# A change to a kernel

A Trainium2 kernel in raw Bass. Each change is traced through the code before it is run; then its result is given, and at the end why.

## The inputs

From the reference program:

~~~python
D_MODEL = 1024
BATCH = 1
SEQ = 1024
DEPTH = 2
DEC_BATCH = 1
DEC_SEQ = 64
PAST_LEN = 2048
CHUNK = 64
N_EVEN = (DEPTH + 1) // 2
N_ODD = DEPTH // 2
EPS = 1e-6
A_HEADS = 16
A_KV_HEADS = 4
A_HEAD_DIM = 64
A_GROUP = A_HEADS // A_KV_HEADS
A_WIDTH = A_HEADS * A_HEAD_DIM
WINDOW = 128
WIN_CHUNKS = -(-WINDOW // CHUNK)
WIN_ROWS = WIN_CHUNKS * CHUNK
B_HEADS = 4
B_DK = 128
B_DV = 256
B_WIDTH = B_HEADS * B_DV
B_LOWRANK = 16
B_GATE_NORM = 16.0
C_WIDTH = 1536
C_BLOCKS = 8
C_BLOCK = C_WIDTH // C_BLOCKS
CONV_W = 4
LRU_C = 8.0
MIX_EVEN = A_WIDTH + B_WIDTH
SPLIT_EVEN = (A_WIDTH, A_KV_HEADS * A_HEAD_DIM, A_KV_HEADS * A_HEAD_DIM,
              B_HEADS * B_DK, B_HEADS * B_DK, B_WIDTH, B_LOWRANK, MIX_EVEN)
IN_EVEN = sum(SPLIT_EVEN)
IN_ODD = 2 * C_WIDTH
kernel_name = "hybrid_swa_gla_rglru_stream_step"
~~~

The reference program's inputs, by name, type and shape:

~~~text
x_prompt: float32 [1, 1024, 1024]
x_sample: float32 [1, 64, 1024]
cache_swa_k: float32 [1, 1, 128, 4, 64]
cache_swa_v: float32 [1, 1, 128, 4, 64]
state_gla: float32 [1, 1, 4, 128, 256]
cache_conv: float32 [1, 1, 3, 1536]
state_lru: float32 [1, 1, 1536]
norm_even: float32 [1, 1024]
w_in_even: float32 [1, 1024, 5648]
w_gate_lr: float32 [1, 16, 512]
b_gate_lr: float32 [1, 512]
sinks: float32 [1, 16]
gla_norm: float32 [1, 256]
w_out_even: float32 [1, 2048, 1024]
norm_odd: float32 [1, 1024]
w_in_odd: float32 [1, 1024, 3072]
conv_w: float32 [1, 4, 1536]
conv_b: float32 [1, 1536]
w_rg_a: float32 [1, 8, 192, 192]
b_rg_a: float32 [1, 1536]
w_rg_i: float32 [1, 8, 192, 192]
b_rg_i: float32 [1, 1536]
lru_lambda: float32 [1, 1536]
w_out_odd: float32 [1, 1536, 1024]
norm_final: float32 [1024]
~~~

## The kernel

This version passes the check below. Parts that the changes do not touch are left out, as marked.

~~~python
from contextlib import ExitStack
import numpy as np
import concourse.bass as bass
from concourse import mybir
F32 = mybir.dt.float32
F32R = mybir.dt.float32r
ALU = mybir.AluOpType
ACT = mybir.ActivationFunctionType
AX = mybir.AxisListType
P = 128
DM = 1024
SEQ, DEC = 1024, 64
LIVE = SEQ + DEC
NCH = 3
CW = 364
TOK = NCH * CW
KD = DM // P
EPS = 1e-6
CHUNK = 64
NCK = LIVE // CHUNK
A_HEADS, A_KV, A_DIM = 16, 4, 64
# ... lines 22 to 27 left out
MIX = 16
OFF_Q, OFF_K, OFF_V, OFF_BQ, OFF_BK, OFF_BV, OFF_LR, OFF_G = 0, 1024, 1280, 1536, 2048, 2560, 3584, 3600
PIECE = 1024
PC_LR, PC_K, PC_V = 0, 1, 3
PC_A, A_PCS = 5, 4
PC_B0 = PC_A + A_KV * A_PCS
PC_B, B_PCS = PC_B0 + 2, 6
PC_OE = PC_B + B_HEADS * B_PCS - 2
PC_C, C_PCS = PC_OE + 2 * KD, 9
# ... lines 37 to 43 stand in the diff
USE_OE = (USE_B[0] + 3 * B_HEADS - 2, USE_B[1] + 3 * B_HEADS - 1)
USE_C = (USE_OE[0] + 4, USE_OE[1] + 4)
USE_OO = (USE_C[0] + 24, USE_C[1] + 24)
VC_N = (0, 8, 16)
VC_BLR = 24
VC_GN = 28
# ... lines 50 to 52 left out
VC_ALL = VC_C + KC * VB
# ... lines 54 to 56 left out
NT = 9
# ... lines 58 to 61 left out
ARENA = 14400
def one(t, k):
    return t[bass.ds(k, 1)].rearrange("a p n -> p (a n)")
def slot(t, k, a=0, b=None):
    return t[:, bass.ds(k, 1), a:t.shape[2] if b is None else b].rearrange("p a n -> p (a n)")
# ... lines 67 to 70 left out
def tile_rows(t):
    return DEC if t == NT - 1 else P
def build_program(nc, xT, weights, vecs_d, consts_d, wlr_d, kc_d, vc_d, sg_d,
# ... lines 74 to 77 left out
    with ctx:
        at_byte = [32 * -(-nc.sbuf_base // 32)]
        def sb(name, shape, dt=F32, at=None):
            size = 4 * int(np.prod(shape[1:]))
            if at is None:
                at = at_byte[0]
                at_byte[0] += 32 * -(-size // 32)
            return nc.alloc_sbuf_tensor_at(name, shape, dt, offset=at)
        def sem(name):
            return ctx.enter_context(nc.semaphore(name))
        H = sb("H", [P, MIX, TOK], F32R)
        y_at = at_byte[0]
        Y = sb("Y", [P, MIX, TOK])
        Yr = sb("Yr", [P, MIX, TOK], F32R, at=y_at)
        raw = sb("raw", [P, 2, PIECE])
        w_hi = sb("w_hi", [P, 2, PIECE], F32R)
        w_lo = sb("w_lo", [P, 2, PIECE], F32R)
        vecs = sb("vecs", [P, VC_ALL])
        consts = sb("consts", [P, CC_ALL])
        ones = sb("ones", [P, P])[:, :]
        wlr_cur = sb("wlr_cur", [P, P])
        rT = sb("rT", [P, NT])
# ... lines 100 to 109 left out
        arena = sb("arena", [P, ARENA])
        ur = sb("ur", [P, 2, 3, TOK], F32R, at=arena_at)
        def part(at, *shape):
            n = int(np.prod(shape))
            assert at + n <= ARENA
            v = arena[:, at:at + n]
            if len(shape) == 2:
                return v.rearrange("p (a b) -> p a b", a=shape[0])
            if len(shape) == 3:
                return v.rearrange("p (a b c) -> p a b c", a=shape[0], b=shape[1])
            return v
        X = part(0, KD, TOK)
        sq = part(KD * TOK, TOK)
        res = part(9 * TOK, 2, TOK)
# ... lines 124 to 131 stand in the diff
        Ssb = part(4616, 3, HEADS, 2 * P)
        PT = part(7688, 2, 2, 4 * P)
        bt = part(9736, 2, HEADS, 2 * P)
        V = Y[:, 8:11, :].rearrange("p a n -> p (a n)")[:, 0:2560].rearrange("p (a n) -> p a n", a=10)
        gt = Y[:, 12, :]
        gz = Y[:, 13, :]
        kT = Y[:, 14:16, :]
        q_of = [kT, q_at, kT, q_at]
        E = part(0, TOK)
        Ei = part(TOK, TOK)
        qg = part(2 * TOK, TOK)
        kg = part(3 * TOK, TOK)
        kd = part(4 * TOK, TOK)
        sq2 = part(2 * TOK, 2, TOK)
        gs = part(5 * TOK, 2, TOK)
        tb = part(7 * TOK, 2, TOK)
        Vb = part(7 * TOK, NT, 256)
        o0 = 7 * TOK + NT * 256
        kdT = part(o0, 2, P)
        aT = part(o0 + 512, 2, P)
        St = part(o0 + 768, 3, 256)
        Sst = part(o0 + 1536, 256)
        qs, ks = gs[:, 0, :], gs[:, 1, :]
        elast = part(o0 + 1792, NCK)
        qf = part(o0 + 1792 + NCK, NCK)
        kf = part(o0 + 1792 + 2 * NCK, NCK)
# ... lines 158 to 162 left out
        U = Y[:, 12:15, :]
        cgz = Y[:, 15, :]
        ps = ctx.enter_context(nc.psum_tensor("ps", [P, 8, 512], F32))
        sets = [ps[:, 0:3, :], ps[:, 3:6, :]]
        def chunks(ap):
            return ap.rearrange("p (c n) -> p c n", c=NCH)
        def setv(s):
            return sets[s][:, :, 0:CW]
# ... lines 171 to 175 left out
        w_in = [sem("w_in0"), sem("w_in1")]
        x_in = [sem(f"x_in{b}") for b in range(KD)]
        vecs_in, consts_in, wlr_in, vcache_in = sem("vecs_in"), sem("consts_in"), sem("wlr_in"), sem("vcache_in")
        k_all_in, kz_in, gstate_in = sem("k_all_in"), [sem("kz_in0"), sem("kz_in1")], sem("gstate_in")
        res_in = [sem("res_in0"), sem("res_in1")]
        x1_saved, k_saved, v_saved, gla_saved = sem("x1_saved"), sem("k_saved"), sem("v_saved"), sem("gla_saved")
        small_saved, y_saved = sem("small_saved"), sem("y_saved")
        ones_set, w_hi_done, w_split = sem("ones_set"), sem("w_hi_done"), sem("w_split")
        half_done, piece_done = sem("half_done"), sem("piece_done")
        drained = [sem("drained0"), sem("drained1")]
        acc_zero, sq_done, acc_done, ssq_done = sem("acc_zero"), sem("sq_done"), sem("acc_done"), sem("ssq_done")
        ms_done, std_done, rt_done, diag_done = sem("ms_done"), sem("std_done"), sem("rt_done"), sem("diag_done")
# ... lines 188 to 193 stand in the diff
        sink_neg = sem("sink_neg")
        s_done, nm_done, ds_done = (sem(n) for n in ("s_done", "nm_done", "ds_done"))
        exp_done, den_done, rcp_done, p_done = sem("exp_done"), sem("den_done"), sem("rcp_done"), sem("p_done")
        pt_done, pt_free, o_done, o_free = sem("pt_done"), sem("pt_free"), sem("o_done"), sem("o_free")
        bias_ready, lora_done, z_act, z_sub, gc_done = (sem(n) for n in (
            "bias_ready", "lora_done", "z_act", "z_sub", "gc_done"))
        q_ready, k0_ready, q0_ready, ks_done, e_done, kd_done, s0_ready, b_gate = (sem(n) for n in (
            "q_ready", "k0_ready", "q0_ready", "ks_done", "e_done", "kd_done", "s0_ready", "b_gate"))
        el_done, y_zeroed = sem("el_done"), sem("y_zeroed")
        at_done, kdt_done, at_masked, kdT_done = (sem(n) for n in (
            "at_done", "kdt_done", "at_masked", "kdT_done"))
        tf_set, f_done = sem("tf_set"), sem("f_done")
        gds_done, s_upd, go_done, go_saved = sem("gds_done"), sem("s_upd"), sem("go_done"), sem("go_saved")
        sq2_done, sq2_added, gn_done, gn_std, gn_rstd, gs_done, bn_done, b_done = (sem(n) for n in (
            "sq2_done", "sq2_added", "gn_done", "gn_std", "gn_rstd", "gs_done", "bn_done", "b_done"))
        y_hi_done, y_lo_done = sem("y_hi_done"), sem("y_lo_done")
        lam_act, nsp_ready, cur_ready, xc_zeroed = (sem(n) for n in (
            "lam_act", "nsp_ready", "cur_ready", "xc_zeroed"))
        cv_step, cv_done, u_hi_done, u_lo_done, cvo_done = (sem(n) for n in (
            "cv_step", "cv_done", "u_hi_done", "u_lo_done", "cvo_done"))
        c_tanh, c_a, c_w, c_sqrt, c_iu, c_b, c_seam, c_scan, c_gy, c_y = (sem(n) for n in (
            "c_tanh", "c_a", "c_w", "c_sqrt", "c_iu", "c_b", "c_seam", "c_scan", "c_gy", "c_y"))
        def fill_part(g, slot):
            for n, sizes in enumerate(FILL if g < A_KV - 1 else FILL_LAST):
                if slot < len(sizes):
                    return n, sum(sizes[0:slot]), sum(sizes[0:slot + 1])
                slot -= len(sizes)
# ... lines 221 to 229 stand in the diff
            def load_run(first, last, order=None):
                if order is not None:
                    for n in range(first, last):
                        load(n // 2, n % 2, order(n))
                    return
                with sp.Fori(first // 2, last // 2) as i:
                    for s in range(2):
                        load(i, s, 2 * i + s)
            def queries_first(n):
                a, b = divmod(n - PC_A, A_PCS)
# ... lines 240 to 269 stand in the diff
        def _(pe):
            def project(s, kts, piece, rhs_hi, rhs_lo, st, first=True, last=True, at0=0, ready=None, half_end=3):
                for n, k in enumerate(kts):
                    if (at0 + n) % 4 == 0:
                        pe.wait_ge(w_split, 2 * piece + ((at0 + n) // 4 + 1))
                    if ready is not None:
                        pe.wait_ge(ready[0], ready[1] + k + 1)
                    w = slice((at0 + n) * P, (at0 + n + 1) * P)
                    for m, (lw, rx) in enumerate(((w_hi, rhs_hi), (w_lo, rhs_hi), (w_hi, rhs_lo))):
                        for c in range(NCH):
                            mm = pe.matmul(sets[st][:, c, 0:CW], lw[:, s, w], rx[:, k, c * CW:(c + 1) * CW],
                                           start=(first and n == 0 and m == 0),
                                           stop=(last and n == len(kts) - 1 and m == 2))
                    if at0 + n == half_end:
                        mm.then_inc(half_done, 1)
                return mm
            H_hi, H_lo = H[:, 0:KD, :], H[:, KD:2 * KD, :]
            K8 = range(KD)
# ... lines 288 to 303 stand in the diff
                    return
# ... lines 305 to 311 stand in the diff
                        if t == 0 and k % 2 == 0:
                            pe.wait_ge(w_split, 2 * piece + (k // 2 + 1))
                        wk = slice((k % 4) * 256, (k % 4) * 256 + 256)
                        s = 1 - k // 4
                        for n, (lx, rw) in enumerate(((H_hi, w_hi), (H_hi, w_lo), (H_lo, w_hi))):
                            mm = pe.matmul(ps[0:m, 6 + t % 2, 0:256], lx[:, k, t * P:t * P + m], rw[:, s, wk],
                                           start=(k == 0 and n == 0), stop=(k == KD - 1 and n == 2))
                        if t == NT - 1 and k % 2:
                            mm.then_inc((half_done, piece_done)[k // 2 % 2], 1)
                    if t < NT - 1 and ks[-1] == KD - 1:
                        mm.then_inc(v_done, 1)
# ... lines 323 to 328 stand in the diff
                    pe.wait_ge(v_free, base + t - 1)
# ... lines 330 to 356 stand in the diff
            pe.wait_ge(drained[1], USE_A1[1])
            def scores(U):
                g, t = divmod(U, NT)
                r = tile_rows(t)
                if t == 0:
                    pe.wait_ge(drained[0], USE_A1[0] + (4 * g - 2 if g else 0))
# ... lines 363 to 365 left out
                k0, k1, c0 = (SEQ, KW, 0) if t == NT - 1 else ((t - 1) * P, (t + 1) * P, 0)
                if t == 0:
                    k0, c0 = 0, P
                for b in range(2):
                    for j in range(2):
                        rows = slice(64 * j, 64 * j + 64)
                        mm = pe.matmul(ps[0:r, 3 + j, 2 * P * b + c0:2 * P * b + c0 + k1 - k0],
                                       q_of[g][rows, b, t * P:t * P + r], kz[rows, g % 2, k0:k1],
                                       start=True, stop=True)
                mm.then_inc(s_done, 1)
# ... lines 376 to 379 left out
            def transposes(U):
                t = U % NT
                r = tile_rows(t)
# ... lines 383 to 385 left out
                for kt, _, rows in key_tiles(t):
                    for j in range(2):
                        for b in range(2):
                            at = (2 * j + b) * P
                            mm = pe.transpose(ps[0:rows, 5 + kt, at:at + r],
                                              Ssb[0:r, U % 3, 2 * b + j, kt * P:kt * P + rows], ident[0:r, 0:r])
                mm.then_inc(pt_done, 1)
            def mix_values(U):
                g, t = divmod(U, NT)
                r = tile_rows(t)
# ... lines 396 to 398 left out
                tiles = key_tiles(t)
                for n, (kt, tile, rows) in enumerate(tiles):
                    for j in range(2):
                        mm = pe.matmul(by_head(ps[64 * j:64 * j + 64, 7, 0:2 * P])[:, :, 0:r],
                                       V[0:rows, tile, A_DIM * g:A_DIM * (g + 1)],
                                       by_head(PT[0:rows, U % 2, kt, 2 * P * j:2 * P * (j + 1)])[:, :, 0:r],
# ... lines 405 to 414 stand in the diff
                n, x0, x1 = fill_part(g, slot)
                piece = PC_A + A_PCS * (g + 1) + n
                if x0 == 0:
                    pe.wait_ge(drained[0], USE_A1[0] + 4 * g + n)
                for x in range(x0, x1):
                    k, m = x // 3, x % 3
                    if k % 4 == 0 and m == 0:
                        pe.wait_ge(w_split, 2 * piece + (k // 4 + 1))
                    lw, rx = ((w_hi, H_hi), (w_lo, H_hi), (w_hi, H_lo))[m]
                    for c in range(NCH):
                        mm = pe.matmul(sets[0][:, c, 0:CW], lw[:, 1 - n % 2, k * P:(k + 1) * P],
                                       rx[:, k, c * CW:(c + 1) * CW], start=(x == 0), stop=(x == 3 * KD - 1))
                    if (k, m) == (3, 2):
                        mm.then_inc(half_done, 1)
                if x1 == 3 * KD:
                    mm.then_inc(piece_done, 1)
# ... lines 431 to 443 left out
            pe.wait_ge(blr_ready, 1)
# ... lines 445 to 449 left out
            def gla_head(i, last):
# ... lines 451 to 456 left out
                pe.wait_ge(v_free, NT * (i + 2))
                T0 = NT * i
                def front(t):
# ... lines 460 to 463 left out
                    cols = slice(t * P, t * P + r)
                    mm = pe.matmul(ps[0:r, t % 2, 0:r], kg[:, cols], qg[:, cols], start=True, stop=True)
                    if r == P:
                        mm = pe.matmul(ps[0:CHUNK, t % 2, CHUNK:P], kd[:, t * P:t * P + CHUNK],
# ... lines 468 to 470 left out
                def back(t):
# ... lines 472 to 484 left out
                    for e in range(2):
                        cols = slice(e * P, (e + 1) * P)
# ... lines 487 to 491 left out
                        mm = pe.matmul(ps[:, 3 + t % 2, e * P:e * P + r], state, qs[:, t * P:t * P + r],
# ... lines 493 to 507 left out
                for c in range(NCH):
                    mm = pe.matmul(sets[1][:, c, 0:CW], ones, sq2[:, 0, c * CW:(c + 1) * CW], start=True, stop=True)
# ... lines 510 to 516 left out
            def out_projection(kt, base, use, ready, last_apart):
                def pair(i, first):
                    for half in range(2):
# ... lines 520 to 531 left out
                        else:
                            for s in range(2):
                                if s and not half:
                                    pe.wait_ge(drained[1], use[1] + i)
                                project(1 - s, range(half * kt, (half + 1) * kt), piece + s, H, Yr, s,
                                        first=not half, last=half == 1).then_inc(piece_done, 1)
# ... lines 538 to 540 left out
                for n in range(4 * last_apart):
# ... lines 542 to 544 left out
                    project(piece % 2, range(n % 2 * kt, (n % 2 + 1) * kt), piece, H, Yr, n // 2,
                            first=n % 2 == 0, last=n % 2 == 1).then_inc(piece_done, 1)
            def out_tile(s, kt, half, k, piece, ready):
                row = half * kt + k
                mm = project(1 - s, [row], piece, H, Yr, s, first=(row == 0), last=(row == 2 * kt - 1), at0=k,
                             ready=(y_lo_done, ready))
# ... lines 551 to 554 left out
            def first_blocks(piece):
                def terms(n, k, ms):
# ... lines 557 to 561 left out
                    for m in ms:
                        lw, rx = ((w_hi, H_hi), (w_lo, H_hi), (w_hi, H_lo))[m]
                        for c in range(NCH):
                            mm = pe.matmul(sets[n][:, c, 0:CW], lw[:, 1 - n, w], rx[:, k, c * CW:(c + 1) * CW],
# ... lines 566 to 586 left out
            def odd_group(i, p, first=False):
# ... lines 588 to 592 left out
                for n in range(2 if first else 0, 3):
                    pe.wait_ge(drained[n % 2], u[n % 2] + n // 2)
                    project((p + n + 1) % 2, K8, piece + n, H_hi, H_lo, n % 2).then_inc(piece_done, 1)
                for m in range(3):
                    kts = ((0, 1), (0, 1, 2), (1, 2))[m]
                    for n in range(2):
# ... lines 599 to 602 left out
                        project((p + 2 * m) % 2, kts, piece + 3 + 2 * m, U_hi, U_lo, v % 2, at0=4 * n,
                                half_end=None).then_inc(piece_done if n else half_done, 1)
                    v = c_use(m, 2)
                    in_block((p + 1 + 2 * m) % 2, v % 2, piece + 4 + 2 * m, u[v % 2] + v // 2)
            odd_group(0, 0, first=True)
            odd_group(0, 1)
            with pe.Fori(1, 2) as i:
# ... lines 610 to 612 left out
            sum_squares(2)
            broadcast(2, 2)
        @block.scalar
        def _(act):
            act.wait_ge(ones_set, 1)
            act.activation(lamt[:, 0:1], ones[:, 0:1], ACT.Square)
            act.dma_start(vecs[:, :], vecs_d).then_inc(vecs_in, 16)
            for b in range(1, KD):
                act.dma_start(X[:, b, :], xT[b]).then_inc(x_in[b], 16)
            act.dma_start(consts[:, :], consts_d).then_inc(consts_in, 16)
            def split_h(n, b):
                act.activation(H[:, b, :], X[:, b, :], ACT.Copy, scale=vecs[:, VC_N[n] + b:VC_N[n] + b + 1])\
                   .then_inc(h_hi_done, 1)
            def norm_roots(n):
                act.wait_ge(ms_done, n + 1)
                act.activation(rT[:, 0:NT - 1], rT[:, 0:NT - 1], ACT.Sqrt)
# ... lines 629 to 635 stand in the diff
                    act.activation(rb[:, SEQ:TOK], ps[:, 6, 0:TOK - SEQ], ACT.Copy).then_inc(rb_done, 1)
                    return
                act.activation(rb[:, SEQ:TOK], ps[:, bank, CW:CW + TOK - SEQ], ACT.Copy).then_inc(rb_done, 1)
            act.wait_ge(vecs_in, 16)
# ... lines 640 to 656 stand in the diff
                                  kT[:, b, c0:c1]).then_inc(done, 16)
            def load_keys(g):
                for j in range(2):
                    act.dma_start(kz[64 * j:64 * j + 64, g % 2, :], k_all[g]).then_inc(kz_in[g % 2], 16)
            def bias_table(g):
                for h in range(HEADS):
# ... lines 663 to 682 stand in the diff
            def gate_tanh_of(st, use):
                act.wait_ge(drained[st], use)
# ... lines 685 to 696 stand in the diff
                    act.activation(E, E, ACT.Exp, scale=-1.0).then_inc(z_act, 1)
# ... lines 698 to 704 stand in the diff
                r = tile_rows(t)
                c0, c1 = key_cols(t)
                for h in range(HEADS):
                    act.wait_ge(nm_done, HEADS * U + h + 1)
                    act.activation(Ssb[0:r, r3, h, c0:c1], Ssb[0:r, r3, h, c0:c1], ACT.Exp,
                                   bias=sm[0:r, r3, 0, h:h + 1], scale=-1.0, accum_out=sm[0:r, r3, 2, h:h + 1])
                act.wait_ge(ds_done, U + 1)
                act.activation(sm[0:r, r3, 3, :], sm[0:r, r3, 1, :], ACT.Exp).then_inc(exp_done, 1)
            def copy_pt(U):
                t = U % NT
                r = tile_rows(t)
# ... lines 716 to 718 left out
                for kt in range(1 if t == 0 else 0, 2):
                    rows = DEC if (kt, t) == (1, NT - 1) else P
                    last = act.activation(by_head(PT[0:rows, U % 2, kt, :])[:, :, 0:r],
                                          by_head(ps[0:rows, 5 + kt, :])[:, :, 0:r], ACT.Copy)
                last.then_inc(pt_free, 1)
            act.wait_ge(blr_ready, 1)
# ... lines 725 to 743 left out
            def decays(h):
                act.wait_ge(gc_done, h + 1)
                act.activation(Ei, E, ACT.Exp, scale=-1.0 / GATE_NORM).then_inc(e_done, 1)
# ... lines 747 to 847 left out
            def group(g, last):
# ... lines 849 to 857 left out
                for m in range(3):
# ... lines 859 to 862 left out
                    act.wait_ge(piece_done, piece + 4 + 2 * m)
# ... lines 864 to 870 left out
                    act.activation(aa, tr, ACT.Exp, bias=cur_n[:, m, 0:1], scale=cur_n[:, m, 0:1]).then_inc(c_a, 1)
# ... lines 872 to 875 left out
                    act.activation(sa, aa, ACT.Square).then_inc(c_a, 1)
                    act.wait_ge(c_w, G + m + 1)
                    act.activation(th, th, ACT.Sqrt).then_inc(c_sqrt, 1)
                    if last and m == 2:
                        act.wait_ge(piece_done, PC_OO)
# ... lines 881 to 884 left out
                    act.activation(gc, cgz, ACT.Tanh, scale=0.5).then_inc(c_tanh, 1)
            with act.Fori(0, KC // 3 - 1) as g:
                group(g, False)
            group(KC // 3 - 1, True)
            with act.Fori(2, KC - 1) as k:
# ... lines 890 to 896 left out
            norm_roots(2)
            for b in range(KD):
                act.wait_ge(xn_done, b + 1)
                act.dma_start(yT[b], X[:, b, :]).then_inc(y_saved, 16)
            act.wait_ge(y_saved, 16 * KD)
            act.wait_ge(small_saved, 32)
            act.wait_ge(gla_saved, 32 * B_HEADS)
            act.wait_ge(k_saved, 32)
# ... lines 905 to 911 stand in the diff
                dve.scalar_tensor_tensor(H[:, KD + b, :], X[:, b, :], vecs[:, VC_N[n] + b:VC_N[n] + b + 1],
                                         H[:, b, :].bitcast(F32), ALU.mult, ALU.subtract).then_inc(h_lo_done, 1)
            def norm_factors(n):
                mean_squares(n)
# ... lines 916 to 924 stand in the diff
                dve.wait_ge(std_done, n + 1)
                for r, c in parts:
                    mm = dve.reciprocal(rT[r, c], rT[r, c])
                mm.then_inc(rt_done, 1)
                dve.wait_ge(rt_done, n + 1)
                dve.tensor_tensor(diag, ident.rearrange("p (a n) -> p a n", a=1).to_broadcast([P, NT, P]),
# ... lines 931 to 945 stand in the diff
            dve.tensor_scalar(nsink[:, :], vecs[:, VC_SINK:VC_SINK + A_HEADS], -1.0, None, ALU.mult)\
# ... lines 947 to 957 stand in the diff
                    dve.wait_ge(gated, before)
                dve.tensor_tensor(chunks(gz), setv(st), chunks(rb), ALU.mult).then_inc(drained[st], 1)
            def gate(k):
                dve.wait_ge(gate_tanh, k + 1)
                dve.scalar_tensor_tensor(slot(Y, k), gt, 1.0, gz, ALU.add, ALU.mult).then_inc(gated, 1)
            def q_in(g, b, st, piece):
                dve.wait_ge(piece_done, piece + 1)
                dve.tensor_tensor(chunks(q_of[g][:, b, :]), setv(st), chunks(rb), ALU.mult).then_inc(drained[st], 1)
            def logits(U):
                g, t = divmod(U, NT)
                r3, r = U % 3, tile_rows(t)
# ... lines 969 to 974 left out
                for h in range(HEADS):
                    b, j = h // 2, h % 2
                    col = HEADS * g + h
                    dve.tensor_tensor_reduce(Ssb[0:r, r3, h, c0:c1], ps[0:r, 3 + j, 2 * P * b + c0:2 * P * b + c1],
                                             bt[0:r, g % 2, h, c0:c1], -float(A_DIM) ** -0.5, nsink[0:r, col:col + 1],
                                             ALU.add, ALU.min, accum_out=sm[0:r, r3, 0, h:h + 1]).then_inc(nm_done, 1)
# ... lines 981 to 1054 left out
            def log_gate(h, use):
# ... lines 1056 to 1059 left out
                for c in range(0, TOK, CHUNK):
                    e = min(c + CHUNK, TOK)
                    last = dve.tensor_tensor_scan(E[:, c:e], ones[:, 0:e - c], Ei[:, c:e], 0.0, ALU.mult, ALU.add)
# ... lines 1063 to 1096 left out
            def head(i, last):
# ... lines 1098 to 1152 left out
                def scale():
# ... lines 1154 to 1159 left out
                    for e in range(2):
                        y = slot(Y, 2 * i + 8 + e)
                        dve.wait_ge(bn_done, 2 * i + e + 1)
                        done = dve.scalar_tensor_tensor(y, y, 0.5, gs[:, e, :], ALU.mult, ALU.mult)
                    done.then_inc(b_done, 1)
                dve.wait_ge(sq2_done, i + 1)
                dve.tensor_tensor(sq2[:, 0, :], sq2[:, 0, :], sq2[:, 1, :], ALU.add).then_inc(sq2_added, 1)
# ... lines 1167 to 1169 left out
                if not last:
# ... lines 1171 to 1175 left out
                    dve.tensor_tensor(Ei, Ei, rb, ALU.mult).then_inc(es_done, 1)
                    dve.tensor_tensor(E, E, rb, ALU.mult).then_inc(es_done, 1)
                    dve.wait_ge(es_done, 2 * i + 2)
                    dve.wait_ge(piece_done, piece + 5)
                    dve.tensor_tensor(chunks(kg), setv(0), chunks(Ei), ALU.mult).then_inc(drained[0], 1)
# ... lines 1181 to 1183 left out
                    dve.wait_ge(piece_done, piece + 6)
                    dve.scalar_tensor_tensor(chunks(qg), setv(1), float(B_DK) ** -0.5, chunks(E), ALU.mult, ALU.mult)\
# ... lines 1186 to 1191 left out
                for k in range(MIX):
# ... lines 1193 to 1196 left out
                        root_inverse()
                    if k == 10:
                        scale()
                    split_mix(k)
            with dve.Fori(0, B_HEADS - 1) as i:
                head(i, False)
# ... lines 1203 to 1209 stand in the diff
                    dve.tensor_tensor(chunks(slot(X, 2 * i + s)), setv(s), chunks(res[:, s, :]), ALU.add)\
                       .then_inc(drained[s], 1)
                def square(i, s):
                    dve.wait_ge(sq_done, KD * n + 2 * i + s + 1)
                    dve.wait_ge(acc_done, KD * n + 2 * i + s)
                    dve.tensor_tensor(acc, acc, sq, ALU.add).then_inc(acc_done, 1)
                with dve.Fori(0, KD // 2 - 1) as i:
# ... lines 1217 to 1220 left out
            lv = vecs[:, VC_C:VC_ALL].rearrange("p (b n) -> p b n", n=VB)
# ... lines 1222 to 1225 left out
            dve.tensor_tensor(nsp[:, :, 0], nsp[:, :, 1], lamt[:, :], ALU.add).then_inc(nsp_ready, 1)
# ... lines 1227 to 1231 left out
            def last_pair_even(i, residual, square):
                residual(i, 0, PC_C - 2)
                square(i, 0)
                dve.wait_ge(piece_done, PC_C)
# ... lines 1236 to 1246 left out
            dve.wait_ge(h_lo_done, 2 * KD)
            dve.memset(xc, 0.0).then_inc(xc_zeroed, 1)
            dve.memset(Y[:, 0:KC, LIVE:TOK], 0.0).then_inc(xc_zeroed, 1)
            dve.wait_ge(xc_zeroed, 2)
            dve.wait_ge(rb_done, 2)
# ... lines 1252 to 1335 left out
            for b in range(KD):
                g = vecs[:, VC_N[2] + b:VC_N[2] + b + 1]
                for x, r in ((X[:, b, 0:SEQ], ps[:, 6:8, :].rearrange("p a n -> p (a n)")),
                             (X[:, b, SEQ:TOK], ps[:, 2, CW:CW + TOK - SEQ])):
                    done = dve.scalar_tensor_tensor(x, x, g, r, ALU.mult, ALU.mult)
                done.then_inc(xn_done, 1)
def kernel(**inputs):
# ... lines 1343 to 1345 left out
    w_in, w_oe = f["w_in_even"][0], f["w_out_even"][0]
# ... lines 1347 to 1373 left out
    for m in range(KD):
        for half in range(2):
            at = 4 * (m // 2) + 2 * half + m % 2
            columns(PC_OE + at, w_oe[half * 8 * P:(half + 1) * 8 * P], block_of(m * P))
            columns(PC_OO + at, w_oo[half * 6 * P:(half + 1) * 6 * P], block_of(m * P))
    for g in range(4):
# ... lines 1380 to 1383 left out
        for n, name in enumerate(("w_rg_a", "w_rg_i")):
# ... lines 1385 to 1388 left out
            for m, kts in enumerate(((0, 1), (0, 1, 2), (1, 2))):
                for x, kt in enumerate(kts):
                    at = 4 * n + x
# ... lines 1392 to 1395 left out
    vecs = np.zeros((P, VC_ALL), dt)
# ... lines 1397 to 1445 left out
~~~

## The check

Each version is built for the chip and then run in the instruction-level simulator with its race detector on. The run must end, and the outputs must be finite and agree with the reference within bounds. A version can fail by a data race, a semaphore race, a deadlock, NaN or inf, wrong values, a read of memory that it has not written, or a refusal by the build. The simulator fills memory that was never written with NaN and refuses most reads of bytes that still belong to an earlier tile.

## Change 1, to the kernel above

~~~diff
--- before.py
+++ after.py
@@ -37,7 +37,7 @@
 PC_OO = PC_C + 4 * C_PCS
 PIECES = PC_OO + 2 * KD + 1
 HALF = PIECE // 2
-USE_A = (2, 1)
+USE_A = (1, 1)
 USE_A1 = (USE_A[0] + 2, USE_A[1] + 2)
 USE_B0 = USE_A1[0] + 4 * (A_KV - 1)
 USE_B = (USE_B0 + 3, USE_A1[1])
@@ -124,8 +124,12 @@
         acc = part(ARENA - 2 * TOK, TOK)
         rb = part(ARENA - TOK, TOK)
         diag = part(9 * TOK, NT, P)
-        blr_raw = part(9 * TOK + NT * P, TOK)
-        blrT = part(ARENA - 2 * TOK, TOK)
+        blr_raw = part(9 * TOK + NT * P, CW)
+        blrT = part(ARENA - 2 * TOK, CW)
+        lr_raw = Y[:, 0, 0:PIECE].rearrange("p (k n) -> p k n", k=KD)
+        w_lr = Y[:, 5, 0:KD * 32].rearrange("p (k n) -> p k n", k=KD)
+        wk_hi, wk_lo = Yr[:, 1:3, 0:PIECE], Yr[:, 3:5, 0:PIECE]
+        sq_of = Y[:, 6:14, :]
         KW = SEQ + WIN + DEC
         q_at = part(0, 2, TOK)
         kz = part(2184, 2, KW)
@@ -188,6 +192,7 @@
         bc_done, rb_done, rt_init, xn_done = sem("bc_done"), sem("rb_done"), sem("rt_init"), sem("xn_done")
         h_hi_done, h_lo_done = sem("h_hi_done"), sem("h_lo_done")
         bc_rest, rb_main = sem("bc_rest"), sem("rb_main")
+        blr_copied, k_ready, lr_in = sem("blr_copied"), sem("k_ready"), sem("lr_in")
         v_done, v_free = sem("v_done"), sem("v_free")
         bt_ready, gate_tanh = sem("bt_ready"), sem("gate_tanh")
         gated, blr_ready, es_done = sem("gated"), sem("blr_ready"), sem("es_done")
@@ -221,9 +226,10 @@
         block = ctx.enter_context(nc.Block())
         @block.sync
         def _(sp):
-            sp.dma_start(raw[:, 0, :], weights[0]).then_inc(w_in[0], 16)
             sp.dma_start(X[:, 0, :], xT[0]).then_inc(x_in[0], 16)
+            sp.dma_start(lr_raw.rearrange("p k n -> p (k n)"), weights[0]).then_inc(lr_in, 16)
             sp.dma_start(raw[:, 1, :], weights[1]).then_inc(w_in[1], 16)
+            sp.dma_start(raw[:, 0, :], weights[2]).then_inc(w_in[0], 16)
             def load(i, s, piece):
                 sp.wait_ge(w_split, 4 * i + 2 * (s - 1))
                 sp.dma_start(raw[:, s, :], one(weights, piece)).then_inc(w_in[s], 16)
@@ -240,30 +246,41 @@
                 return PC_A + A_PCS * a + (b + 2) % A_PCS if 1 <= a < A_KV else n
             def by_block(end):
                 return lambda n: {end - 3: end - 2, end - 2: end - 3}.get(n, n)
-            load_run(2, PC_B0 + 1, queries_first)
+            load_run(3, PC_B0 + 1, queries_first)
             load_run(PC_B0 + 1, PC_C - 5)
             load_run(PC_C - 5, PC_C + 1, by_block(PC_C))
             load_run(PC_C + 1, PIECES)
         @block.gpsimd
         def _(pool):
-            def split(i, s, first):
-                pool.wait_ge(w_in[s], 16 * i + 16)
+            def split(i, s, first, hi=None, lo=None):
+                hi, lo = w_hi[:, s, :] if hi is None else hi, w_lo[:, s, :] if lo is None else lo
+                pool.wait_ge(w_in[s], 16 * i + 16 * s)
                 for h in range(2):
                     cols = slice(h * HALF, (h + 1) * HALF)
                     if not first:
                         pool.wait_ge((half_done, piece_done)[h], 2 * i + (s - 1))
-                    pool.tensor_tensor(w_hi[:, s, cols].rearrange("p (k n) -> p k n", n=P),
+                    pool.tensor_tensor(hi[:, cols].rearrange("p (k n) -> p k n", n=P),
                                        raw[:, s, cols].rearrange("p (k n) -> p k n", n=P), every_tile_ones,
                                        ALU.mult).then_inc(w_hi_done, 1)
-                    pool.wait_ge(w_hi_done, 4 * i + (2 * s + h + 1))
-                    pool.tensor_tensor(w_lo[:, s, cols], raw[:, s, cols], w_hi[:, s, cols].bitcast(F32),
+                    pool.wait_ge(w_hi_done, 4 * i + (2 * s + h - 1))
+                    pool.tensor_tensor(lo[:, cols], raw[:, s, cols], hi[:, cols].bitcast(F32),
                                        ALU.subtract).then_inc(w_split, 1)
             every_tile_ones = ones.rearrange("p (k n) -> p k n", k=1).to_broadcast([P, HALF // P, P])
             pool.memset(ones, 1.0).then_inc(ones_set, 1)
             pool.wait_ge(ones_set, 1)
-            for s in range(2):
-                split(0, s, True)
-            with pool.Fori(1, PIECES // 2) as i:
+            pool.wait_ge(vecs_in, 16)
+            pool.wait_ge(lr_in, 16)
+            for h in range(2):
+                ks = slice(4 * h, 4 * h + 4)
+                g = vecs[:, VC_N[0] + 4 * h:VC_N[0] + 4 * h + 4].rearrange("p (k n) -> p k n", n=1)
+                pool.tensor_tensor(w_lr[:, ks, :], lr_raw[:, ks, 0:32], g.to_broadcast([P, 4, 32]),
+                                   ALU.mult).then_inc(w_split, 1)
+            for piece in range(PC_K, PC_V):
+                n = piece - PC_K
+                split(piece // 2, piece % 2, True, wk_hi[:, n, :], wk_lo[:, n, :])
+            for piece in range(PC_V, PC_V + 3):
+                split(piece // 2, piece % 2, piece < PC_V + 2)
+            with pool.Fori(PC_V, PIECES // 2) as i:
                 for s in range(2):
                     split(i, s, False)
         @block.tensor
@@ -288,16 +305,16 @@
             def in_block(s, st, piece, before):
                 pe.wait_ge(drained[st], before)
                 project(s, K8, piece, H_hi, H_lo, st).then_inc(piece_done, 1)
-            def sum_squares(n):
+            def sum_squares(n, bank=7):
                 pe.wait_ge(acc_done, KD * (n + 1))
                 for t in range(NT):
                     m = TOK - SEQ if t == NT - 1 else P
-                    mm = pe.matmul(ps[0:m, 7, t:t + 1], acc[:, t * P:t * P + m], ones[:, 0:1], start=True, stop=True)
+                    mm = pe.matmul(ps[0:m, bank, t:t + 1], acc[:, t * P:t * P + m], ones[:, 0:1], start=True, stop=True)
                 mm.then_inc(ssq_done, 1)
-            def broadcast(n, bank):
+            def broadcast(n, bank, main=6):
                 pe.wait_ge(diag_done, n + 1)
                 for c in range(2):
-                    mm = pe.matmul(ps[:, 6 + c, :], ones, diag[:, 4 * c:4 * c + 4, :].rearrange("p t n -> p (t n)"),
+                    mm = pe.matmul(ps[:, main + c, :], ones, diag[:, 4 * c:4 * c + 4, :].rearrange("p t n -> p (t n)"),
                                    start=True, stop=True)
                 if bank is None:
                     mm.then_inc(bc_done, 1)
@@ -305,7 +322,7 @@
                 mm = pe.matmul(ps[:, bank, CW:CW + TOK - SEQ], ones, diag[:, NT - 1, 0:TOK - SEQ],
                                start=True, stop=True)
                 mm.then_inc(bc_done, 1)
-            def project_v(piece, base, between=None):
+            def project_v(piece, base, between=None, sums=None):
                 def v_tile(t, ks):
                     m = TOK - SEQ if t == NT - 1 else P
                     for k in ks:
@@ -323,6 +340,8 @@
                 for half in range(2):
                     for t in range(2):
                         v_tile(t, range(4 * half, 4 * half + 4))
+                if sums:
+                    sums()
                 for t in range(2, NT):
                     if between and t == 3:
                         between()
@@ -330,27 +349,40 @@
                     v_tile(t, K8)
             pe.wait_ge(ones_set, 1)
             def low_rank_input(k):
-                mm = project(0, [k], PC_LR, H_hi, H_lo, 0, first=(k == 0), last=(k == KD - 1), at0=k,
-                             ready=(h_lo_done, 0))
-                if k == KD - 1:
-                    mm.then_inc(piece_done, 1)
-            for k in range(3):
+                pe.wait_ge(x_in[k], 16)
+                if k % 4 == 0:
+                    pe.wait_ge(w_split, k // 4 + 1)
+                for c in range(NCH):
+                    mm = pe.matmul(ps[32 * c:32 * c + 32, 6, 0:CW], w_lr[:, k, :], X[:, k, c * CW:(c + 1) * CW],
+                                   start=(k == 0), stop=(k == KD - 1))
+                if k % 4 == 3:
+                    mm.then_inc((half_done, piece_done)[k // 4], 1)
+            def keys(n, k, ms):
+                pe.wait_ge(w_split, 2 * (PC_K + n) + k // 4 + 1)
+                pe.wait_ge(h_hi_done, k + 1)
+                if 2 in ms:
+                    pe.wait_ge(h_lo_done, k + 1)
+                w = slice(k * P, (k + 1) * P)
+                for m in ms:
+                    lw, rx = ((wk_hi, H_hi), (wk_lo, H_hi), (wk_hi, H_lo))[m]
+                    for c in range(NCH):
+                        mm = pe.matmul(sets[1 - n][:, c, 0:CW], lw[:, n, w], rx[:, k, c * CW:(c + 1) * CW],
+                                       start=(k == 0 and m == 0), stop=(k == KD - 1 and m == 2))
+                if 2 in ms and k % 4 == 3:
+                    mm.then_inc((half_done, piece_done)[k // 4], 1)
+            for k in K8:
                 low_rank_input(k)
+                keys(0, k, (0, 1))
             for k in K8:
-                if k + 3 < KD:
-                    low_rank_input(k + 3)
-                b = project(1, [k], PC_K, H_hi, H_lo, 1, first=(k == 0), last=(k == KD - 1), at0=k)
-            b.then_inc(piece_done, 1)
-            pe.wait_ge(drained[0], 1)
-            for k in K8:
-                if k == 2:
-                    sum_squares(0)
-                if k == 6:
-                    broadcast(0, 5)
-                a = project(0, [k], PC_K + 1, H_hi, H_lo, 0, first=(k == 0), last=(k == KD - 1), at0=k)
-            a.then_inc(piece_done, 1)
-            pe.wait_ge(rb_done, 1)
-            project_v(PC_V, 0)
+                keys(1, k, (0, 1))
+            for n in range(2):
+                for k in K8:
+                    keys(n, k, (2,))
+            pe.wait_ge(blr_copied, 1)
+            def first_sums():
+                pe.wait_ge(drained[1], 1)
+                sum_squares(0, 3)
+            project_v(PC_V, 0, lambda: broadcast(0, 3, 4), first_sums)
             for n in range(A_PCS):
                 in_block(1 - n % 2, n % 2, PC_A + n, USE_A[n % 2] + n // 2)
             pe.wait_ge(v_free, NT)
@@ -405,10 +437,11 @@
                                        start=(n == 0), stop=(n == len(tiles) - 1))
                 mm.then_inc(o_done, 1)
             def low_rank(h, before):
-                pe.wait_ge(wlr_in, 16 * h + 16)
+                pe.wait_ge(wlr_in, 48 * h + 48)
                 pe.wait_ge(drained[0], before)
                 for c in range(NCH):
-                    mm = pe.matmul(sets[0][:, c, 0:CW], wlr_cur[:, :], blrT[:, c * CW:(c + 1) * CW],
+                    rows = slice(32 * c, 32 * c + 32)
+                    mm = pe.matmul(sets[0][:, c, 0:CW], wlr_cur[rows, :], blrT[rows, :],
                                    start=True, stop=True)
                 mm.then_inc(lora_done, 1)
             def fill(g, slot):
@@ -629,7 +662,8 @@
                 act.activation(rT[0:TOK - SEQ, NT - 1:NT], rT[0:TOK - SEQ, NT - 1:NT], ACT.Sqrt).then_inc(std_done, 1)
             def norm_copy(n, bank):
                 act.wait_ge(bc_done, n + 1)
-                main = act.activation(rb[:, 0:SEQ].rearrange("p (a n) -> p a n", a=2), ps[:, 6:8, :], ACT.Copy)
+                at = 6 if n else 4
+                main = act.activation(rb[:, 0:SEQ].rearrange("p (a n) -> p a n", a=2), ps[:, at:at + 2, :], ACT.Copy)
                 if bank is None:
                     main.then_inc(rb_main, 1)
                     act.wait_ge(bc_rest, 1)
@@ -640,17 +674,32 @@
             for b in range(KD):
                 act.wait_ge(x_in[b], 16)
                 split_h(0, b)
-                if b:
-                    act.wait_ge(acc_done, b)
-                act.activation(sq, X[:, b, :], ACT.Square).then_inc(sq_done, 1)
+            for b in range(KD):
+                act.activation(sq_of[:, b, :], X[:, b, :], ACT.Square).then_inc(sq_done, 1)
             act.dma_start(k_all[:, :, SEQ:SEQ + WIN], kc_d).then_inc(k_all_in, 16)
+            act.wait_ge(piece_done, PC_LR + 1)
+            act.activation(blr_raw[0:96, :], ps[0:96, 6, 0:CW], ACT.Copy).then_inc(blr_copied, 1)
+            act.wait_ge(piece_done, PC_K + 1)
+            act.activation(chunks(kT[:, 0, :]), setv(1), ACT.Copy).then_inc(drained[1], 1)
+            norm_roots(0)
+            def first_values(t):
+                r = tile_rows(t)
+                if t < NT - 1:
+                    act.wait_ge(v_done, t + 1)
+                else:
+                    act.wait_ge(piece_done, PC_V + 2)
+                act.activation(V[0:r, t if t < 8 else 9, :], ps[0:r, 6 + t % 2, 0:256], ACT.Copy,
+                               scale=rT[0:r, t:t + 1]).then_inc(v_free, 1)
+            act.wait_ge(acc_done, KD)
             act.dma_start(V[:, 8, :], vc_d).then_inc(vcache_in, 16)
-            act.wait_ge(piece_done, PC_LR + 1)
-            act.activation(chunks(blr_raw), setv(0), ACT.Copy).then_inc(drained[0], 1)
-            norm_roots(0)
-            norm_copy(0, 5)
+            act.wait_ge(rt_done, 1)
+            for t in range(2):
+                first_values(t)
+            norm_copy(0, 3)
+            for t in range(2, 4):
+                first_values(t)
             for b in range(2):
-                act.wait_ge(drained[1 - b], b + 1)
+                act.wait_ge(*((k_ready, 1), (drained[0], 1))[b])
                 for dst, c0, c1, d0, done in ((k_all, 0, SEQ, 0, k_all_in), (k_all, SEQ, LIVE, SEQ + WIN, k_all_in),
                                               (k_out, SEQ - WIN, LIVE, 0, k_saved)):
                     act.dma_start(dst[2 * b:2 * b + 2, :, d0:d0 + c1 - c0].rearrange("g d n -> (g d) n"),
@@ -663,20 +712,13 @@
                     col = CC_SLOPE + HEADS * g + h
                     last = act.activation(bt[:, g % 2, h, :], dist, ACT.Copy, scale=consts[:, col:col + 1])
                 last.then_inc(bt_ready, 1)
+            for t in range(4, NT):
+                first_values(t)
             act.wait_ge(k_all_in, 80)
             act.wait_ge(h_lo_done, KD)
             act.wait_ge(acc_done, KD)
             load_keys(0)
             load_keys(1)
-            act.wait_ge(rt_done, 1)
-            for t in range(NT):
-                r = tile_rows(t)
-                if t < NT - 1:
-                    act.wait_ge(v_done, t + 1)
-                else:
-                    act.wait_ge(piece_done, PC_V + 2)
-                act.activation(V[0:r, t if t < 8 else 9, :], ps[0:r, 6 + t % 2, 0:256], ACT.Copy,
-                               scale=rT[0:r, t:t + 1]).then_inc(v_free, 1)
             act.wait_ge(v_free, NT)
             act.dma_start(v_out[0:P, :], V[:, 7, :]).then_inc(v_saved, 16)
             act.dma_start(v_out[P:P + DEC, :], V[0:DEC, 9, :]).then_inc(v_saved, 16)
@@ -685,12 +727,15 @@
                 act.activation(gt, gz, ACT.Tanh, scale=0.5).then_inc(gate_tanh, 1)
             for n in range(2):
                 gate_tanh_of(n, USE_A[n] + 1)
+            def load_low_rank(src):
+                for c in range(NCH):
+                    act.dma_start(wlr_cur[32 * c:32 * c + 32, :], src[0:32, :]).then_inc(wlr_in, 16)
             def gate_bias(h):
                 act.activation(cur_b[:, 0:1], vecs[:, bass.ds(VC_BLR + h, 1)], ACT.Copy).then_inc(bias_ready, 1)
             def log_gate(h, steps=range(3)):
                 if 0 in steps:
                     act.wait_ge(lora_done, h + 1)
-                    act.dma_start(wlr_cur[:, :], one(wlr_d, h + 1)).then_inc(wlr_in, 16)
+                    load_low_rank(one(wlr_d, h + 1))
                     act.activation(chunks(E), setv(0), ACT.Abs, bias=cur_b[:, 0:1]).then_inc(z_act, 1)
                 if 1 in steps:
                     act.wait_ge(z_act, 3 * h + 1)
@@ -698,7 +743,7 @@
                 if 2 in steps:
                     act.wait_ge(z_act, 3 * h + 2)
                     act.activation(E, E, ACT.Ln, bias=1.0).then_inc(z_act, 1)
-            act.dma_start(wlr_cur[:, :], wlr_d[0]).then_inc(wlr_in, 16)
+            load_low_rank(wlr_d[0])
             act.activation(cur_b[:, 0:1], vecs[:, VC_BLR:VC_BLR + 1], ACT.Copy).then_inc(bias_ready, 1)
             def exponents(U):
                 t, r3 = U % NT, U % 3
@@ -905,7 +950,6 @@
             act.wait_ge(v_saved, 32)
         @block.vector
         def _(dve):
-            dve.memset(acc, 0.0).then_inc(acc_zero, 1)
             dve.memset(rT[:, :], 1.0).then_inc(rt_init, 1)
             def split_h(n, b):
                 dve.wait_ge(h_hi_done, KD * n + b + 1)
@@ -916,9 +960,10 @@
                 inverse_roots(n)
             def mean_squares(n):
                 dve.wait_ge(ssq_done, n + 1)
+                bank = 7 if n else 3
                 parts = [(slice(0, P), slice(0, NT - 1)), (slice(0, TOK - SEQ), slice(NT - 1, NT))]
                 for r, c in parts:
-                    mm = dve.tensor_scalar(rT[r, c], ps[r, 7, c], 1.0 / DM, EPS, ALU.mult, ALU.add)
+                    mm = dve.tensor_scalar(rT[r, c], ps[r, bank, c], 1.0 / DM, EPS, ALU.mult, ALU.add)
                 mm.then_inc(ms_done, 1)
             def inverse_roots(n):
                 parts = [(slice(0, P), slice(0, NT - 1)), (slice(0, TOK - SEQ), slice(NT - 1, NT))]
@@ -931,15 +976,16 @@
                                   rT[:, :].rearrange("p (a n) -> p a n", n=1).to_broadcast([P, NT, P]),
                                   ALU.mult).then_inc(diag_done, 1)
             dve.wait_ge(ones_set, 1)
-            dve.wait_ge(acc_zero, 1)
             dve.wait_ge(rt_init, 1)
             dve.wait_ge(vecs_in, 16)
             for b in range(KD):
                 split_h(0, b)
-                if b:
-                    dve.wait_ge(acc_done, b)
+            dve.wait_ge(sq_done, 2)
+            dve.tensor_tensor(acc, sq_of[:, 0, :], sq_of[:, 1, :], ALU.add).then_inc(acc_done, 2)
+            for b in range(2, KD):
+                dve.wait_ge(acc_done, b)
                 dve.wait_ge(sq_done, b + 1)
-                dve.tensor_tensor(acc, acc, sq, ALU.add).then_inc(acc_done, 1)
+                dve.tensor_tensor(acc, acc, sq_of[:, b, :], ALU.add).then_inc(acc_done, 1)
             dve.wait_ge(consts_in, 16)
             norm_factors(0)
             dve.wait_ge(h_lo_done, KD)
@@ -947,11 +993,14 @@
                .then_inc(sink_neg, 1)
             dve.wait_ge(sink_neg, 1)
             dve.wait_ge(rb_done, 1)
-            dve.wait_ge(piece_done, PC_K + 1)
-            dve.tensor_tensor(chunks(kT[:, 0, :]), setv(1), chunks(rb), ALU.mult).then_inc(drained[1], 1)
             dve.wait_ge(piece_done, PC_K + 2)
             dve.tensor_tensor(chunks(kT[:, 1, :]), setv(0), chunks(rb), ALU.mult).then_inc(drained[0], 1)
-            dve.tensor_tensor(blrT, blr_raw, rb, ALU.mult).then_inc(blr_ready, 1)
+            dve.wait_ge(drained[0], 1)
+            dve.tensor_tensor(kT[:, 0, :], kT[:, 0, :], rb, ALU.mult).then_inc(k_ready, 1)
+            for c in range(NCH):
+                rows = slice(32 * c, 32 * c + 32)
+                done = dve.tensor_tensor(blrT[rows, :], blr_raw[rows, :], rb[rows, c * CW:(c + 1) * CW], ALU.mult)
+            done.then_inc(blr_ready, 1)
             def gate_in(st, piece, before):
                 dve.wait_ge(piece_done, piece + 1)
                 if before is not None:
@@ -1203,7 +1252,7 @@
             head(B_HEADS - 1, True)
             def out_residual(n, base, res_base, last_pair):
                 dve.memset(acc, 0.0).then_inc(acc_zero, 1)
-                dve.wait_ge(acc_zero, n + 1)
+                dve.wait_ge(acc_zero, n)
                 def residual(i, s, done=None):
                     dve.wait_ge(piece_done, base + 4 * i + s + 3 if done is None else done)
                     dve.wait_ge(res_in[s], 16 * (i + res_base + 1))
~~~

### Trace

**Step 1, the hunks in order.**
- `USE_A` becomes (1, 1); `USE_A1`, `USE_B0`, `USE_B` follow from it.
- `blr_raw` and `blrT` shrink to CW columns. New views in Y: `lr_raw` row 0, `w_lr` row 5, `wk_hi` rows 1-2, `wk_lo` rows 3-4, `sq_of` rows 6-13.
- New semaphores `blr_copied`, `k_ready`, `lr_in`.
- SP: weights[0] goes to `lr_raw`, weights[1] and [2] to raw slots 1 and 0; loads start at 3.
- Pool: scales `w_lr`, splits pieces 1 and 2 into `wk_*`, 3 to 5 statically, then loops from 3.
- PE: `sum_squares` and `broadcast` take banks; low rank goes to bank 6 on three quadrants; new `keys`; `project_v` gains hooks; `low_rank` contracts 32 rows.
- ACT: squares into `sq_of`, copies `blr_raw` and `kT[:, 0]`, values interleaved, three `wlr` DMAs per head.
- DVE: no first acc memset, bank 3 statistics, in-place key scaling, `blrT` by quadrant, `acc_zero` shifted.

**Step 2, piece counters.** Piece 0 no longer touches `w_in` or `w_hi_done`. Piece 1 (i=0, s=1) waits `16 * i + 16 * s` = 16, the first load of slot 1. Piece 2 waits 16 on slot 0; piece 3 waits 32. Piece 6 (i=3, s=0) waits 48, after loads 2, 4, 6.
`w_hi_done` for piece 1, h=0 is 1; for piece 6, h=0 it is 11, after ten increments from pieces 1 to 5. `w_split` still gets two from piece 0. SP load 3 waits 4, so piece 1 has left raw slot 1; load 4 waits 6, so piece 2 has left slot 0.

**Step 3, reuse of w_hi and w_lo.** Pieces 3 and 4 are first writers of slots 1 and 0. Piece 5 waits `half_done` and `piece_done` at 4. Increments are low rank (k=3, k=7), keys 0, keys 1, then piece 3 of V: four of each at the end of piece 3. `project_v` reads slot `1 - k // 4`, so piece 3 is slot 1. The counts meet. The last static piece is 5 and `Fori(PC_V, ...)` begins at piece 6, with none skipped.

**Step 4, low rank on PE.** `pe.matmul(ps[32 * c:32 * c + 32, 6, 0:CW], w_lr[:, k, :], X[:, k, ...])` puts three groups in one bank. Do their starts clear each other? The PSUM page of the Trainium skill makes clearing per bank and written quadrant; each has M=32 in its own quadrant, so they are independent. Operands are both F32, X is awaited by `x_in[k]`, and `w_lr` by `w_split` at 1 then 2. Pool awaits `lr_in` and `vecs_in`.
Only 32 of the 128 weight columns are kept. The host packing is left out, so nothing printed contradicts B_LOWRANK = 16 at the front.

**Step 5, keys.** keys(0) uses banks 3-5, keys(1) banks 0-2. Each starts at k=0, m=0 and stops at k=7, m=2; nothing else enters those banks meanwhile. `w_split` waits are 3, 4, 5, 6, each matching its half. Terms 0 and 1 read H_hi after `h_hi_done`; term 2 waits `h_lo_done`. Pool writes wk through Yr as F32R, so the view's dtype fits the matmul.

**Step 6, bank 6 and banks 3-5 afterwards.** V tiles write bank 6 only after `pe.wait_ge(blr_copied, 1)`. `first_sums` waits `drained[1]` at 1, which ACT's copy of set 1 gives, before bank 3 is written.
DVE reads bank 3 after `ssq_done`; the broadcast into 3, 4 and 5 waits `diag_done`, which follows that read. ACT copies `ps[:, 4:6, :]` and bank 3 after `bc_done`.
The wait `pe.wait_ge(rb_done, 1)` is gone. Can A piece 1 overwrite set 1 before ACT reads it, `drained[1]` being already 1? A piece 0 comes first on PE and waits `drained[0]` at 1. That increment is DVE's `kT[:, 1]`, issued after `dve.wait_ge(rb_done, 1)`. The chain covers ACT's copy, so that suspicion goes away.

**Step 7, a cycle between PE, ACT and DVE?** PE tile t=2 needs `v_free` 1, which ACT gives after `acc_done` 8, `rt_done` 1 and `v_done` 1. `rt_done` needs only the sums already issued. At t=3 PE broadcasts, then needs `v_free` 2, given before ACT's `norm_copy`. At t=4 it needs 3, given after `norm_copy`, whose `bc_done` came at t=3. ACT then waits `k_ready`, which DVE gives from `rb_done` and `piece_done` 3. At t=6 `v_free` 5 follows the key DMAs; the last, t=8, needs 7. `v_done` for tile t is always issued earlier. No cycle.

**Step 8, aliases in Y.** V occupies rows 8, 9 and part of 10, inside `sq_of`. ACT's `vc_d` DMA and its value copies come after `act.wait_ge(acc_done, KD)`, so DVE has read every square. gt (row 12) is covered by that wait, gz (row 13) by DVE's `ssq_done`. `gate(0)` over `lr_raw` and the later gates over the wk rows come after `piece_done` 3 and more. Where `y_zeroed` is raised is left out.

**Step 9, aliases in the arena.** `blrT` lies over acc; DVE writes it after `rb_done`, which follows the sums. `kz` lies over X: ACT has waited `piece_done` 1 (PE's reads), `h_lo_done` and `acc_done`. `bt` lies over diag and `blr_raw`; its printed use follows `act.wait_ge(blr_ready, 1)`, if the calls are in the lines after that.

**Step 10, DVE.** `acc_done` gets 2, then six ones: 8, what PE waits for. The first sum writes acc whole, so the memset is not missed. Is an increment of 2 legal on a compute instruction? The overview in the Trainium skill says compute semaphores go by 1, against 16 for DMA, and no printed compute line adds more. No tool refusal is shown; this stays a residual H risk.
`acc_zero` in `out_residual` n=1 waits 1, its own memset; n=2 waits 2.
The in-place `kT[:, 0]` reads ACT's copy: `ssq_done` follows PE's wait on `drained[1]`, so it is ordered. `k_ready` guards the DMA.

**Step 11, quadrant low rank.** `blr_raw[rows]`, `rb[rows]` and `blrT[rows]` start in the same quadrant, so the VectorE hang condition does not arise. PE multiplies rows 32c by `wlr_cur[rows]` into bank c; row tiles meet different banks. Three DMAs give 48 per head and the wait is `48 * h + 48`. The reload waits `lora_done`. Rows 96-127 are neither written nor read.

**Step 12, drained counts.** `drained[0]` loses the old `blr_raw` copy, so A starts at 1; `drained[1]` still has one before A. `gate_tanh_of(n, USE_A[n] + 1)` waits 2 on each, the first A drains.

**Step 13, weighing.** No fault was followed to its end. The riskiest new access is set 1 being reused after the broadcast; A piece 0's wait on `drained[0]`, behind `rb_done`, closes it. What remains is the increment of 2 and the unseen weight packing. A pass is forecast.

Verdict before the run: it passes the check (chance of passing: 77 in 100).

### Result

The version passed the check. It also gave the right result on a Trainium2 chip.

## Why change 1 passed

A near version failed with a semaphore race:

~~~text
SemaphoreRace: Pool (I-188) waits for semaphore $100 w_in0 >= 16, which can be met by SP (I-75) (incremented it to 16) and also by SP (I-77) (incremented it to 32): on hardware the wait may pass after either.
~~~

From that version to this one:

~~~diff
--- before.py
+++ after.py
@@ -193,5 +193,5 @@
         h_hi_done, h_lo_done = sem("h_hi_done"), sem("h_lo_done")
         bc_rest, rb_main = sem("bc_rest"), sem("rb_main")
-        blr_copied, k_ready = sem("blr_copied"), sem("k_ready")
+        blr_copied, k_ready, lr_in = sem("blr_copied"), sem("k_ready"), sem("lr_in")
         v_done, v_free = sem("v_done"), sem("v_free")
         bt_ready, gate_tanh = sem("bt_ready"), sem("gate_tanh")
@@ -228,5 +228,5 @@
         def _(sp):
             sp.dma_start(X[:, 0, :], xT[0]).then_inc(x_in[0], 16)
-            sp.dma_start(lr_raw.rearrange("p k n -> p (k n)"), weights[0]).then_inc(w_in[0], 16)
+            sp.dma_start(lr_raw.rearrange("p k n -> p (k n)"), weights[0]).then_inc(lr_in, 16)
             sp.dma_start(raw[:, 1, :], weights[1]).then_inc(w_in[1], 16)
             sp.dma_start(raw[:, 0, :], weights[2]).then_inc(w_in[0], 16)
@@ -255,5 +255,5 @@
             def split(i, s, first, hi=None, lo=None):
                 hi, lo = w_hi[:, s, :] if hi is None else hi, w_lo[:, s, :] if lo is None else lo
-                pool.wait_ge(w_in[s], 16 * i + 16)
+                pool.wait_ge(w_in[s], 16 * i + 16 * s)
                 for h in range(2):
                     cols = slice(h * HALF, (h + 1) * HALF)
@@ -270,5 +270,5 @@
             pool.wait_ge(ones_set, 1)
             pool.wait_ge(vecs_in, 16)
-            pool.wait_ge(w_in[0], 16)
+            pool.wait_ge(lr_in, 16)
             for h in range(2):
                 ks = slice(4 * h, 4 * h + 4)
~~~

The place where the near version broke was the first wait on `w_in[0]`. SP issues the load of `lr_raw` and then the load of `raw[:, 0, :]` from weights[2] with no wait between them.

In the near version both added 16 to `w_in[0]`, and Pool's `pool.wait_ge(w_in[0], 16)` before scaling `w_lr` could be met by either load. That fits the message: `w_in0 >= 16` met by one SP increment to 16 and another to 32. The two loads are likely I-75 and I-77. The message states the checker's rule. The DMA page gives the chip's reason: two DMAs in flight that share a semaphore can fill its count before the first has landed.

Here `.then_inc(lr_in, 16)` with `pool.wait_ge(lr_in, 16)` gives the low-rank load its own semaphore. Slot 0's first load is then weights[2], so `pool.wait_ge(w_in[s], 16 * i + 16 * s)` asks 16 for piece 2 (i=1, s=0) and 16 for piece 1 (i=0, s=1).

The next load of slot 0, piece 4, first waits `w_split` at 4*2 - 2 = 6, which piece 2's own split supplies. So no later increment can meet the wait for 16.

The trace in hindsight. The forecast was right. Step 2 decided it: it recounted the `w_in` waits as 16, 16, 32 and 48, and tied loads 3 and 4 to `w_split` at 4 and 6. Step 2 did not say outright that the low-rank load needs a semaphore apart from slot 0; step 4 only notes that Pool awaits `lr_in`.

Recounted.

The result settles step 10's doubt: the `acc_done` increment of 2 on a VectorE instruction was accepted by build and checker, and the chip run was right, although the skill's overview speaks of 1. It also clears the doubts resting on left-out lines: weight packing in step 4, `y_zeroed` in step 8 and the `bias_table` call in step 9.

To carry over. When a DMA is redirected to a new buffer, check whether another DMA in flight increments the same semaphore. If so, and a wait asks for less than the sum of their increments, and the increment it leaves out is ordered neither after that wait nor after the increments it counts, give it its own, and recount each later wait on the old one. The three loads on `wlr_in` may share it, since the wait of `48 * h + 48` asks for all of them.
